# A change to a kernel

A Trainium2 kernel in raw Bass for eight cores. Each change is traced through the code before it is run; then its result is given, and at the end why.

## The inputs

From the reference program:

~~~python
D_MODEL = 1024
BATCH = 1
SEQ = 1024
DEPTH = 1
HEAD_DIM = 64
SWA_Q_HEADS = 8
SWA_KV_HEADS = 2
SWA_GROUP = SWA_Q_HEADS // SWA_KV_HEADS
WINDOW = 128
BLOCK = 128
FOX_HEADS = 8
ROPE_THETA = 10000.0
SWA_Q_W = SWA_Q_HEADS * HEAD_DIM
SWA_KV_W = SWA_KV_HEADS * HEAD_DIM
FOX_W = FOX_HEADS * HEAD_DIM
MIX_WIDTH = SWA_Q_W + FOX_W
IN_PROJ_W = SWA_Q_W + 2 * SWA_KV_W + 3 * FOX_W + FOX_HEADS
PEER_HEADS = 8
PEER_N_KEYS = 128
PEER_N_EXPERTS = PEER_N_KEYS ** 2
PEER_QUERY_DIM = 256
PEER_HALF = PEER_QUERY_DIM // 2
PEER_TOPK = 16
PEER_CHUNK = 128
PLE_DIM = 256
RMS_EPS = 1e-6
kernel_name = "hymba_swa_fox_peer_layer"
_drawn_inputs = setup_inputs
def setup_inputs(seed: int = 0) -> dict:
    key = jax.random.key(seed)
    ks = jax.random.split(key, 20)
    f32 = jnp.float32
    D = D_MODEL
    def nrm(k, shape, scale):
        return jax.random.normal(k, shape, f32) * scale
    def gain(k, shape):
        return 1.0 + 0.02 * jax.random.normal(k, shape, f32)
    return {
        "x": jax.random.normal(ks[0], (BATCH, SEQ, D), f32),
        "p": jax.random.normal(ks[1], (DEPTH, BATCH, SEQ, PLE_DIM), f32),
        "norm_mix_g": gain(ks[2], (DEPTH, D)),
        "w_in": nrm(ks[3], (DEPTH, D, IN_PROJ_W), D ** -0.5),
        "b_forget": jax.random.uniform(ks[4], (DEPTH, FOX_HEADS), f32, 1.0, 4.0),
        "sinks": nrm(ks[5], (DEPTH, SWA_Q_HEADS), 0.5),
        "g_out_a": gain(ks[6], (DEPTH, SWA_Q_W)),
        "g_out_b": gain(ks[7], (DEPTH, FOX_W)),
        "w_out": nrm(ks[8], (DEPTH, MIX_WIDTH, D), MIX_WIDTH ** -0.5),
        "norm_ffn_g": gain(ks[9], (DEPTH, D)),
        "w_query": nrm(ks[10], (DEPTH, D, PEER_HEADS * PEER_QUERY_DIM), D ** -0.5),
        "sub_keys": nrm(ks[11], (DEPTH, 2, PEER_N_KEYS, PEER_HALF), PEER_HALF ** -0.5),
        "expert_u": nrm(ks[12], (DEPTH, PEER_N_EXPERTS, D), D ** -0.5),
        "expert_v": nrm(ks[13], (DEPTH, PEER_N_EXPERTS, D), PEER_HEADS ** -0.5),
        "norm_ple_g": gain(ks[14], (DEPTH, D)),
        "w_ple_gate": nrm(ks[15], (DEPTH, D, D), D ** -0.5),
        "w_ple_proj": nrm(ks[16], (DEPTH, PLE_DIM, D), PLE_DIM ** -0.5),
        "norm_final_g": gain(ks[17], (D,)),
    }
def setup_inputs(seed=0):
    import zlib
    import numpy as np
    out = dict(_drawn_inputs(seed))
    spreads = {}
    factors = {'sinks': 7.428,
     'g_out_a': 10.719,
     'g_out_b': 11.135,
     'norm_ffn_g': 10.625,
     'norm_ple_g': 64.0,
     'norm_final_g': 8.299}
    for name, (base, spread) in spreads.items():
        noise = np.random.default_rng([zlib.crc32(name.encode()), seed]).standard_normal(out[name].shape)
        drawn = base * np.exp(spread * noise) if base else spread * noise
        out[name] = __import__('jax').numpy.asarray(drawn.astype(out[name].dtype))
    for name, factor in factors.items():
        out[name] = (out[name] * factor).astype(out[name].dtype)
    return out
~~~

## The kernel

This version passes the check below. Parts that the changes do not touch are left out, as marked.

~~~python
from contextlib import ExitStack
import numpy as np
import concourse.bass as bass
from concourse import mybir
F32 = mybir.dt.float32
F32R = mybir.dt.float32r
BF16 = mybir.dt.bfloat16
U32 = mybir.dt.uint32
ACT = mybir.ActivationFunctionType
ALU = mybir.AluOpType
AX = mybir.AxisListType
NCORES = 8
P = 128
T = 1024
NB = T // P
# ... lines 16 to 18 left out
HALF = 512
HEAD = 64
SWA_HEADS, SWA_KV, FOX_HEADS = 8, 2, 8
PAIRS = 4
# ... lines 23 to 29 left out
PEER_HEADS, KEYS, TOPK = 8, 128, 16
SEL = PEER_HEADS * TOPK
# ... lines 32 to 34 left out
LOWEST = -3.4e38
SCALE = HEAD ** -0.5
def spread(ap, at, n):
    shape = list(ap.shape)
    return ap.unsqueeze(at).broadcast_to(shape[:at] + [n] + shape[at:])
def joined(ap):
    return ap.rearrange("p a b -> p (a b)")
class Tools:
    def __init__(self, nc):
        self.nc, self.held = nc, []
    def sem(self, name):
        self.held.append(self.nc.alloc_semaphore(name=name))
        return self.held[-1]
    def sems(self, name, n):
        return [self.sem(f"{name}{s}") for s in range(n)]
    def recycle(self):
        self.nc.clear_and_free_semaphores(self.held)
        self.nc.all_engine_barrier()
        self.held = []
    def sb(self, ctx, name, shape, dt=F32, side="left"):
        return ctx.enter_context(self.nc.sbuf_tensor(name, shape, dt, side=side))
    def ps(self, ctx, name, shape, dt=F32):
        return ctx.enter_context(self.nc.psum_tensor(name, shape, dt))
class Chain:
# ... lines 59 to 66 stand in the diff
    pe.matmul(out, lhs_hi, rhs_lo, start=False, stop=False)
    return pe.matmul(out, lhs_lo, rhs_hi, start=False, stop=last)
class Pieces:
    VALUES, QUERIES, KEYS = range(0, DC), range(DC, 2 * DC), range(2 * DC, 2 * DC + PAIRS)
    N = KEYS.stop
    RAW, SLOTS = 5, 3
    def __init__(self, tl, first, ctx, d):
        self.d = d
        self.hi = tl.sb(ctx, "piece_hi", [P, self.SLOTS, D], F32R, "right")
        self.lo = tl.sb(ctx, "piece_lo", [P, self.SLOTS, D], F32R, "right")
        self.gain = tl.sb(ctx, "piece_gain", [P, DC], F32, "right")
        self.gain_loaded = tl.sem("piece_gain_loaded")
        self.loaded = first.sems("piece_loaded", self.N - 1) + [tl.sem("piece_last_loaded")]
# ... lines 80 to 113 left out
    def gain_keys(self, pool, p):
        pool.wait_ge(self.loaded[p], 16)
        rows = self.held(p).rearrange("p (k f) -> p k f", k=DC)
        pool.tensor_tensor(rows, rows, spread(self.gain[:], 2, P), ALU.mult).then_inc(self.gained, 1)
    def split_hi(self, act, p):
# ... lines 119 to 121 left out
        if p in self.KEYS:
            act.wait_ge(self.gained, p - self.KEYS.start + 1)
            act.copy(self.parts(p)[0], self.held(p)).then_inc(self.hi_ready, 1)
        else:
            act.mul(self.parts(p)[0], self.held(p), self.row_gain(p)).then_inc(self.hi_ready, 1)
    def split_lo(self, engine, p):
        hi, lo = self.parts(p)
        engine.wait_ge(self.hi_ready, p + 1)
        if p in self.KEYS:
            q = engine.tensor_tensor(lo, self.held(p), hi.bitcast(F32), ALU.subtract)
        else:
            q = engine.scalar_tensor_tensor(out=lo, in0=self.held(p), scalar=self.row_gain(p), in1=hi.bitcast(F32),
                                            op0=ALU.mult, op1=ALU.subtract)
        q.then_inc(self.last_lo_ready if p == self.N - 1 else self.lo_ready, 1)
def keep_fox_values(dve, v, rstd, t, product):
    return dve.tensor_scalar(v[:, t, V_FOX:V_KEEP].rearrange("p (n w) -> p n w", n=2),
                             product[:, V_FOX:2 * HALF - V_FOX].rearrange("p (n w) -> p n w", n=2)[:, :, 0:V_PART],
                             rstd[:, t:t + 1], None, ALU.mult)
def values_and_queries(nc, tl, d, const, banks, h, v, swa_k, queries, xt_hi, xt_lo, rstd, pieces):
# ... lines 141 to 143 left out
    PARTS = [slice(n * DC // 2, (n + 1) * DC // 2) for n in range(2)]
# ... lines 145 to 149 left out
    with ExitStack() as ctx:
# ... lines 151 to 169 left out
        rstd_ready = tl.sem("mix_rstd_ready")
# ... lines 171 to 177 left out
        def cols(i):
            return slice(ORDER[i] * P, (ORDER[i] + 1) * P)
# ... lines 180 to 230 left out
        def _(act):
            def hi(i):
                act.wait_ge(xt_loaded[i], 16)
                act.copy(xt_hi[:, :, cols(i)], xt_in[:, i % XT]).then_inc(hi_ready, 1)
            def hi_part(i, part):
                act.wait_ge(xt_part_loaded[part * len(TOGETHER) + i], 16)
                act.copy(xt_hi[:, PARTS[part], cols(i)], xt_in[:, i, PARTS[part]]).then_inc(hi_ready, 1)
            def stats(i):
# ... lines 239 to 242 left out
                act.activation(square[:, i % 2, :], source(i), ACT.Square,
                               accum_out=ssq[:, t:t + 1]).then_inc(squared, 1)
                act.wait_ge(squared, i + 1)
                act.activation(root[:, t:t + 1], ssq[:, t:t + 1], ACT.Sqrt, scale=1.0 / D,
# ... lines 247 to 276 left out
            for p in pieces.KEYS[:pieces.SLOTS]:
                pieces.split_hi(act, p)
        @block.vector
        def _(dve):
# ... lines 281 to 288 left out
            def invert(i):
                t = ORDER[i]
                dve.wait_ge(rooted, i + 1)
                dve.reciprocal(rstd[:, t:t + 1], root[:, t:t + 1]).then_inc(rstd_ready, 1)
            def keep(i):
                o = out[turn_of(i) % OUTS]
                t = ORDER[i]
                dve.wait_ge(rstd_ready, i + 1)
                dve.wait_ge(out_ready, i + 1)
                if t >= PREV:
                    dve.tensor_scalar(v[:, t, 0:V_FOX], o[:, 0, 0:V_FOX], rstd[:, t:t + 1], None, ALU.mult)
                    dve.tensor_scalar(swa_k[:, t - PREV, :], o[:, 1, V_PART:V_PART + P], rstd[:, t:t + 1], None, ALU.mult)
                keep_fox_values(dve, v, rstd, t, joined(o)).then_inc(out_read, 1)
# ... lines 302 to 332 left out
            dve.tensor_scalar(queries[:], joined(out[Q_TURN % OUTS]), rstd[:, OWN:OWN + 1], None, ALU.mult) \
                .then_inc(out_read, 1)
            split(pieces.KEYS[:pieces.SLOTS])
            keep(NB - 2)
        @block.gpsimd
        def _(pool):
# ... lines 339 to 341 left out
            for p in pieces.KEYS[:pieces.SLOTS]:
                pieces.gain_keys(pool, p)
        @block.tensor
        def _(pe):
# ... lines 346 to 363 left out
            def own_queries():
                bank_free(Q_TURN)
                for k in range(DC):
                    pieces.wait_split(pe, DC + k)
                    w = pieces.parts(DC + k)
                    for n in range(2):
                        now = slice(n * HALF, (n + 1) * HALF)
                        q = three_passes(pe, out[Q_TURN % OUTS][:, n, :], xt_hi[:, k, cols(0)], xt_lo[:, k, cols(0)],
                                         w[0][:, now], w[1][:, now], k == 0, k == DC - 1)
# ... lines 373 to 383 left out
def keys_and_decay(nc, tl, ctx, d, const, banks, xt_hi, xt_lo, rstd, v, swa_k, queries, pieces, att, scratch):
# ... lines 385 to 397 left out
    z, z_neg, neg_abs, e, soft, low, log_f, after = (
        tl.sb(ctx, f"kd_{n}", [P, NB, FOX_HEADS])
        for n in ("z", "z_neg", "neg_abs", "e", "soft", "low", "log_f", "after"))
# ... lines 401 to 416 left out
    step = tl.sem("kd_step")
# ... lines 418 to 438 left out
    def halves(u):
        return slice(u * HEAD, (u + 1) * HEAD)
# ... lines 441 to 455 left out
    def keep_head_hi(act, c, u):
        act.copy(att["fox_k"][2 * c + u][halves(u), :], keys_f32[halves(u), :]).then_inc(hi_read, 1)
# ... lines 458 to 476 left out
        for rows, n, part in ((att["key_rows"], 0, key_hi), (att["key_rows"], 1, key_lo),
                              (query_rows, 2, query_hi), (query_rows, 3, query_lo)):
# ... lines 479 to 481 left out
    def scalar(act):
# ... lines 483 to 494 left out
        act.copy(rstd_row[:, 0:HALF], turned[:, 0].rearrange("p c t -> p (c t)")).then_inc(row_ready, 1)
# ... lines 496 to 498 left out
        act.copy(token_sums[:], total[:, 0, 0:NB * FOX_HEADS]).then_inc(sums_kept, 1)
        act.wait_ge(turned_ready, 1)
        for kind in (FOX, SWA):
            for u in range(2):
                for to in range(2):
                    q = act.mul(heads_of(kind, "hi", u, to), turned[halves(u), kind, :, :], SCALE)
# ... lines 505 to 507 left out
    def gpsimd(pool):
        pool.memset(head_pick[:], 0.0).then_inc(pick_cleared, 1)
        pool.wait_ge(rstd_split, 1)
        for part, of in ((rstd_diag_hi, rstd_hi), (rstd_diag_lo, rstd_lo)):
            pool.tensor_tensor(part[:], spread(const["ident"][:], 1, NB), spread(of[:].bitcast(F32), 2, P), ALU.mult) \
# ... lines 513 to 520 left out
        pool.tensor_tensor(att["fox_rows"][:], spread(query_rows[:].bitcast(F32), 1, FOX_HEADS),
                           spread(head_pick[:], 2, P), ALU.mult).then_inc(masked, 1)
    def vector(dve):
        chain = Chain(dve, step)
        def scale(c):
# ... lines 526 to 528 left out
            dve.tensor_tensor(keys_f32[:], joined(out[c % 2][:]), rstd_row[:], ALU.mult) \
                .then_inc(scaled_ready, 1)
        def rotate(x, heads, block_of, to):
# ... lines 532 to 534 left out
            for s in range(2):
                now = slice(s * HEAD // 2, (s + 1) * HEAD // 2)
                dve.tensor_tensor(part[:, :, s, :], view[:, :, 1 - s, :], spread(sin[:, block_of, now], 1, heads),
                                  ALU.mult)
            chain.step(dve.tensor_tensor(straight[:, to, 0:n].rearrange("p (g f) -> p g f", g=heads),
                                         x.rearrange("p (g f) -> p g f", g=heads),
                                         spread(cos[:, block_of, :], 1, heads), ALU.mult))
            dve.tensor_tensor(x, straight[:, to, 0:n], partner[:, to, 0:n], ALU.add).then_inc(rotated, 1)
        keep_fox_values(dve, v, rstd, VALUES_ORDER[-1], joined(banks["turned"][:]))
        chain.step(dve.tensor_copy(rstd_hi[:], rstd[:]))
        dve.tensor_tensor(rstd_lo[:], rstd[:], rstd_hi[:].bitcast(F32), ALU.subtract).then_inc(rstd_split, 1)
        dve.tensor_copy(att["ident16"][:], const["ident"][:])
        dve.wait_ge(small_loaded, 16 * N_SMALL)
        chain.step(dve.tensor_tensor(z[:], v[:, :, V_FORGET:V_KEEP], spread(bias[:], 1, NB), ALU.add))
        dve.tensor_scalar(low[:], z[:], 0.0, None, ALU.min)
        chain.step(dve.tensor_scalar(z_neg[:], z[:], -1.0, None, ALU.mult))
# ... lines 551 to 553 left out
        chain.step(dve.tensor_tensor(log_f[:], low[:], soft[:], ALU.subtract))
        chain.step(dve.memset(after[:, OWN, :], 0.0))
        for t in reversed(range(OWN)):
            w = dve.tensor_tensor(after[:, t, :], after[:, t + 1, :], log_f[:, t + 1, :], ALU.add)
            if t:
                chain.step(w)
# ... lines 560 to 563 left out
        scale(0)
# ... lines 565 to 568 left out
        dve.tensor_scalar(att["neg_sinks"][:], att["sinks"][:], -1.0, None, ALU.mult)
        scale(1)
        dve.wait_ge(summed, 1)
        chain.step(dve.tensor_tensor(sums[:], joined(total[0:FOX_HEADS, :, :]), key_mask[:], ALU.add))
        chain.step(dve.tensor_copy(key_hi[:], sums[:]))
        chain.step(dve.tensor_tensor(key_lo[:], sums[:], key_hi[:].bitcast(F32), ALU.subtract))
        own = slice(OWN * P, T)
        dve.tensor_scalar(query_hi[:], key_hi[:, own].bitcast(F32), -1.0, None, ALU.mult)
        dve.tensor_scalar(query_lo[:], key_lo[:, own].bitcast(F32), -1.0, None, ALU.mult).then_inc(parts_ready, 1)
        dve.wait_ge(turned_ready, 1)
        for kind in (FOX, SWA):
            dve.wait_ge(q_hi_ready, (FOX, SWA).index(kind) + 1)
            for u in range(2):
                for to in range(2):
                    q = dve.scalar_tensor_tensor(out=heads_of(kind, "lo", u, to), in0=turned[halves(u), kind, :, :],
                                                 scalar=SCALE, in1=heads_of(kind, "hi", u, u).bitcast(F32),
                                                 op0=ALU.mult, op1=ALU.subtract)
        q.then_inc(q_ready, 1)
        keep_lo(dve, 1)
        scale(2)
# ... lines 589 to 597 left out
        scale(3)
    def tensor(pe):
        def keys(c):
            p = pieces.KEYS[c]
            w = pieces.parts(p)
            pieces.wait_split(pe, p)
            if c >= 2:
                pe.wait_ge(scaled_ready, c - 1)
            for n in range(2):
                now = slice(n * HALF, (n + 1) * HALF)
                for k in range(DC):
                    rows = slice(k * P, (k + 1) * P)
                    q = three_passes(pe, out[c % 2][:, n, :], w[0][:, rows], w[1][:, rows],
                                     xt_hi[:, k, now], xt_lo[:, k, now], k == 0, k == DC - 1)
            q.then_inc(pieces.used, 1)
        keys(0)
# ... lines 614 to 621 left out
        keys(1)
        pe.wait_ge(logs_ready, 1)
        in_block = total[:, 0, 0:NB * FOX_HEADS]
        pe.matmul(in_block, later[:], joined(log_f[:]), start=True, stop=False)
        pe.matmul(in_block, ones[:].bitcast(F32), joined(after[:]), start=False, stop=True).then_inc(token_summed, 1)
# ... lines 627 to 636 left out
        keys(2)
# ... lines 638 to 642 left out
        keys(3)
    sems = {"small_loaded": (small_loaded, 16 * N_SMALL), "keys": lo_read, "scaled": scaled_ready, "masked": masked,
# ... lines 645 to 648 left out
def attention(nc, tl, ctx, const, v, att, ready, keep_last, keys_used, banks, mixed, h, w, loaded, norms, ahead):
# ... lines 650 to 679 left out
    act_t, halves = norms["act_t"], [slice(n * HALF, (n + 1) * HALF) for n in range(2)]
    product_of = (banks["wide"], banks["y"])
    OUT = 0
# ... lines 683 to 690 left out
    def vector(dve):
        def maximum(u, c):
# ... lines 693 to 695 left out
            if u in FOX:
                dve.tensor_reduce(neg_max[:, u:u + 1], joined(fox_s[u][:]), AX.X, ALU.max,
                                  negate=True).then_inc(max_ready[u], 1)
                return
            dve.tensor_reduce(neg_cap[:], swa_s[:], AX.X, ALU.max, negate=True).then_inc(capped, 1)
# ... lines 701 to 711 left out
        def take(u, c):
# ... lines 713 to 718 left out
            dve.tensor_tensor(total[:], row_sum[:, 2:4], sink_e[:], ALU.add).then_inc(totalled, 1)
# ... lines 720 to 726 left out
        for c in range(PAIRS):
# ... lines 728 to 738 left out
            dve.tensor_tensor(mixed[:, fox_at:fox_at + 2 * HEAD].rearrange("p (h d) -> p h d", d=HEAD),
                              o[:, 0:2, :], spread(inv[:, 0:2], 2, HEAD), ALU.mult)
            swa = mixed[:, 0:SWA_HEADS * HEAD].rearrange("p (u c d) -> p u c d", u=2, d=HEAD)
            dve.tensor_tensor(swa[:, :, c, :], o[:, 2:4, :], spread(inv[:, 2:4], 2, HEAD),
                              ALU.mult).then_inc(o_read, 1)
        dve.wait_ge(loaded["row_gains"], 16)
        dve.wait_ge(mixed_turned, 2)
        for i, k in enumerate(LATE[2:]):
            q = dve.tensor_scalar(act_t[:, k, :], turned_at(len(EARLY) + 2 + i), w["row_gains"][:, OUT, k:k + 1], None,
                                  ALU.mult)
        q.then_inc(act_t_ready[1], 1)
        dve.wait_ge(norms["rooted"], 1)
        dve.reciprocal(norms["rstd"][:, OUT, 0:2], norms["root"][:, OUT, 0:2]).then_inc(norms["rstd_ready"], 1)
        dve.wait_ge(norms["rstd_ready"], 1)
        for n in range(2):
            for g in range(2):
                dve.wait_ge(norms["wide_ready"], 2 * n + g + 1)
                q = dve.scalar_tensor_tensor(out=h[:, halves[n]], in0=product_of[g][:, n, :],
                                             scalar=norms["rstd"][:, OUT, g:g + 1], in1=h[:, halves[n]],
                                             op0=ALU.mult, op1=ALU.add)
# ... lines 759 to 762 left out
    def scalar(act):
        for c in range(PAIRS):
            for u in FOX:
# ... lines 766 to 769 left out
                act.activation(fox_p[:, u, :], joined(fox_s[u][:]), ACT.Exp, bias=neg_max[:, u:u + 1],
                               accum_out=row_sum[:, u:u + 1]).then_inc(prob[u], 1)
# ... lines 772 to 780 left out
            for g in range(2):
                q = act.activation(swa_p[:, g, :], swa_s[:, g, :], ACT.Exp,
                                   bias=neg_max[:, 2 + g:3 + g], accum_out=row_sum[:, 2 + g:3 + g])
            q.then_inc(prob[SWA], 1)
        act.wait_ge(loaded["row_gains"], 16)
        for part, chunks in enumerate((EARLY, LATE[:2])):
            act.wait_ge(mixed_turned, part + 1)
            for i, k in enumerate(chunks):
                q = act.mul(act_t[:, k, :], turned_at(len(EARLY) * part + i), w["row_gains"][:, OUT, k:k + 1])
# ... lines 790 to 793 left out
        for n in range(2):
            act.activation(norms["square"][:, n, :], mixed[:, halves[n]], ACT.Square,
                           accum_out=norms["ssq"][:, OUT, n:n + 1]).then_inc(norms["squared"], 1)
        act.wait_ge(norms["squared"], 2)
        act.activation(norms["root"][:, OUT, 0:2], norms["ssq"][:, OUT, 0:2], ACT.Sqrt, scale=1.0 / HALF,
                       bias=const["eps"][:, 0:1]).then_inc(norms["rooted"], 1)
    def tensor(pe):
        def score(u, c):
# ... lines 802 to 814 left out
            pe.wait_ge(ready["keys"], 2 * c + u + 1)
            for n in range(2):
                now = slice(n * HALF, (n + 1) * HALF)
                out = fox_s[u][:, n, :]
                for part in ("fox_q_hi", "fox_q_lo"):
                    pe.matmul(out, att[part][:, head, :], att["fox_k"][head][:, now],
# ... lines 821 to 824 left out
                q = pe.matmul(out, att["fox_rows"][:, head, :], att["key_rows"][:, now], start=False, stop=True)
# ... lines 826 to 910 left out
def rest(nc, tl, ctx, d, const, h, banks, norms, mixed, ple, w, loaded, stored, out_dram):
    GROUP = 8
    GROUPS = SEL // GROUP
    DIAGS = GROUP
    U_HOME, U_LATER, V_HOME = GROUP, GROUP, PEER_HEADS
    U_RING = U_HOME + U_LATER
    U_SHRINKS = SEL - 2 * TOPK
    GATE_SPLIT = [range(DC // 2), range(DC // 2, DC)]
    GATE_LO_AFTER = (3, GROUP + 3)
    SPLIT = range(SEL - GROUP, SEL)
    WHOLE = range(SPLIT.start)
    ident, eps = const["ident"], const["eps"]
    square, ssq, mean, root, rstd, act_t = (norms[n] for n in ("square", "ssq", "mean", "root", "rstd", "act_t"))
    squared, rooted, rstd_ready, wide_ready, projected, h_ready, h_step = (
        norms[n] for n in ("squared", "rooted", "rstd_ready", "wide_ready", "projected", "h_ready", "h_step"))
# ... lines 926 to 930 left out
    scores = tl.sb(choosing, "scores", [P, PEER_HEADS, 2, KEYS])
# ... lines 932 to 935 left out
    best = tl.sb(ctx, "best", [P, PEER_HEADS, TOPK])
# ... lines 937 to 941 left out
    iota = tl.sb(ctx, "iota", [P, TOPK])
    top_v = tl.sb(ctx, "top_v", [P, 2, TOPK])
    top_p = tl.sb(ctx, "top_p", [P, 2, TOPK], U32)
    left = tl.sb(ctx, "left", [P, 2, KEYS])
    pair_sum = tl.sb(ctx, "pair_sum", [P, TOPK, TOPK])
    pair_left = tl.sb(ctx, "pair_left", [P, TOPK * TOPK])
    neg_best = tl.sb(ctx, "neg_best", [P, PEER_HEADS])
    place = tl.sb(ctx, "place", [P, TOPK], U32)
    digit_u = tl.sb(ctx, "digit_u", [P, 2, TOPK], U32)
    pick = tl.sb(ctx, "pick", [P, 2, TOPK, TOPK])
    key = tl.sb(ctx, "key", [P, 2, TOPK])
    expert = tl.sb(ctx, "expert", [P, SEL], U32)
    expert_half = tl.sb(ctx, "expert_half", [P, 2, TOPK], U32)
    gate_e = tl.sb(ctx, "gate_e", [P, PEER_HEADS, TOPK])
    gate_sum = tl.sb(ctx, "gate_sum", [P, PEER_HEADS])
    gate_inv = tl.sb(ctx, "gate_inv", [P, PEER_HEADS])
# ... lines 958 to 963 left out
    u_slots = [*(u_home[:, n, :] for n in range(U_HOME)), *(u_later[:, n, :] for n in range(U_LATER))]
    v_spare = tl.sb(ctx, "v_spare", [P, 2, D])
    v_slots = [*(v_spare[:, n, :] for n in range(2)), scaled[:], w["gain_ffn"][:], *(v_home[:, n, :] for n in range(V_HOME)),
               *(w["ple_proj"][:, n, :] for n in range(2)), joined(act_t[:]), mixed[:]]
    V_RING = len(v_slots)
    V_EARLY = 4
    LAG, LAG_EARLY = V_RING, V_RING + GROUP
    CATCH_UP = range(SEL // 2, SEL // 2 + 2 * GROUP)
    def v_issued(j):
        if j >= CATCH_UP.stop:
            return j - LAG + 1
# ... lines 975 to 981 stand in the diff
        return (j // U_RING if j < U_SHRINKS else U_SHRINKS // U_RING + (j - U_SHRINKS) // U_LATER) + 1
    def v_row(j, cols=slice(0, D)):
        return v_slots[j % V_RING][:, cols]
    product = tl.sb(ctx, "product", [P, 2, D], BF16)
    dot = tl.sb(ctx, "dot", [P, SEL])
    gelu = tl.sb(ctx, "gelu", [P, SEL])
    coef = tl.sb(ctx, "coef", [P, SEL])
# ... lines 989 to 994 stand in the diff
    OUT_COLS = [GATE_COLS[0], slice(GATE_COLS[0].stop, D)]
    gained = mixed[:, OUT_COLS[0]]
    gate_out = [wide[:, 0, 0:3 * P], wide[:, 1, 0:3 * P], s_bank[0][:, 0:2 * P]]
    iota_loaded = tl.sem("iota_loaded")
    ple_out = tl.sem("ple_out")
    ple_ready = tl.sem("ple_ready")
    mean_ready = tl.sem("mean_ready")
    scaled_ready = tl.sems("scaled_ready", 2)
    turned_ready = norms["turned_ready"]
    act_t_ready = tl.sems("act_t_ready", 2)
    q_ready = tl.sem("q_ready")
    query_ready = tl.sem("query_ready")
# ... lines 1007 to 1012 stand in the diff
    gate_inv_ready = tl.sem("gate_inv_ready")
    gate_ready = tl.sem("gate_ready")
    u_loaded = tl.sems("u_loaded", U_RING)
    v_loaded = tl.sems("v_loaded", V_RING)
    v_half_loaded = tl.sems("v_half_loaded", len(SPLIT))
    dotted = tl.sem("dotted")
    gelu_ready = tl.sem("gelu_ready")
    coef_ready = tl.sem("coef_ready")
    diag_ready = tl.sem("diag_ready")
    summed = tl.sem("summed")
# ... lines 1023 to 1031 left out
    OUT, FFN, PLE_NORM, LAST = range(4)
    halves = [slice(n * HALF, (n + 1) * HALF) for n in range(2)]
    SCORE_AFTER = {1: (0, 1), **{i: (i - 1,) for i in range(3, 2 * PEER_HEADS)}}
    SCORE_AFTER[2 * PEER_HEADS - 1] = (2 * PEER_HEADS - 2, 2 * PEER_HEADS - 1)
    def sync(sp):
        sp.dma_start(w["gate"][:], d["w_ple_gate"].rearrange("(k p) d -> p k d", p=P)).then_inc(loaded["ple_gate"], 16)
        def load_query(c):
            sp.dma_start(w["query"][1][:, c], d["w_query"][PEER_HEADS + c]).then_inc(loaded["query"][2 + c // 4], 16)
# ... lines 1040 to 1044 left out
        for c in range(PEER_HEADS):
            if c not in projected_first:
                load_query(c)
        for n in range(2):
            sp.wait_ge(scaled_ready[n], 1)
            sp.dma_start(out_dram[:, OUT_COLS[n]], scaled[:, OUT_COLS[n]]).then_inc(stored, 16)
        sp.wait_ge(stored, 32)
    def gpsimd(pool):
        def gather(rows, table, index, arrived):
            pool.indirect_dma_start(out=rows, out_offset=None, in_=table,
                                    in_offset=bass.IndirectOffsetOnAxis(ap=index, axis=0)).then_inc(arrived, 16)
# ... lines 1056 to 1062 stand in the diff
            if j >= U_RING:
                pool.wait_ge(dotted, j - (U_RING if j < U_SHRINKS else U_LATER) + 1)
            gather(u_slots[u_slot(j)], d["expert_u"][:, :], expert[:, j:j + 1], u_loaded[u_slot(j)])
        def v_whole(i):
            if i == V_EARLY - 1:
                pool.wait_ge(xn_ready, 1)
            if i == V_EARLY:
                pool.wait_ge(q_ready, 2 * PEER_HEADS)
                pool.wait_ge(ple_out, 1)
            if i >= V_RING:
                pool.wait_ge(summed, i - V_RING + 1)
            gather(v_row(i), v_table, expert[:, i:i + 1], v_loaded[i % V_RING])
        def v_half(j, n):
            if n == 0:
                pool.wait_ge(summed, j - V_RING + 1)
            at = j % TOPK
# ... lines 1079 to 1084 left out
        for i in range(SEL - LAG, WHOLE.stop):
            v_whole(i)
        pool.wait_ge(experts_ready, 2 * PEER_HEADS + 1)
# ... lines 1088 to 1091 left out
        pool.tensor_tensor(gained, h[:, OUT_COLS[0]], w["gain_final"][:, OUT_COLS[0]], ALU.mult) \
            .then_inc(gained_ready, 1)
    def scalar(act):
        done = [2]
        def squares(norm, n, src, cols):
            if done[0] >= 2:
                act.wait_ge(squared, done[0] - 1)
            act.activation(square[:, done[0] % 2, 0:cols.stop - cols.start], src[:, cols], ACT.Square,
                           accum_out=ssq[:, norm, n:n + 1]).then_inc(squared, 1)
            done[0] += 1
        def roots(norm):
            act.wait_ge(mean_ready, norm)
            act.activation(root[:, norm, 0:1], mean[:, norm:norm + 1], ACT.Sqrt, scale=1.0 / D,
                           bias=eps[:, 0:1]).then_inc(rooted, 1)
        def take_turned(i):
            act.wait_ge(turned_ready, 2 * (i - 1) + 1)
            for k in range(DC // 2):
                act.mul(act_t[:, k, :], turned[:, k, :], w["row_gains"][:, i, k:k + 1]).then_inc(act_t_ready[0], 1)
        for n in range(2):
            act.wait_ge(h_ready, n + 1)
            squares(FFN, n, h, halves[n])
            if n == 0:
                take_turned(1)
        roots(FFN)
        for i in range(2 * PEER_HEADS):
            act.wait_ge(q_ready, i + 1)
            if i >= 2:
# ... lines 1119 to 1131 stand in the diff
            act.activation(gelu[:, at], dot[:, at], ACT.Gelu).then_inc(gelu_ready, 1)
        def diagonals(g):
            act.wait_ge(coef_ready, g + 1)
            for j in range(g * GROUP, (g + 1) * GROUP):
                if j >= DIAGS:
                    act.wait_ge(summed, j - DIAGS + 1)
                act.mul(diag[:, j % DIAGS, :], ident[:], coef[:, j:j + 1]).then_inc(diag_ready, 1)
        def gate_weights_hi(k):
            act.mul(w["gate_hi"][:, k, :], w["gate"][:, k, :], w["row_gains"][:, 2, k:k + 1]).then_inc(gate_hi_ready, 1)
        gate_exp(0)
        gate_exp(1)
        for i in range(PEER_HEADS):
            activate(2 * i)
            if i == 0:
                act.wait_ge(ple_out, 1)
                act.copy(ple[:], joined(wide[:])).then_inc(ple_ready, 1)
            if i == PEER_HEADS - 1:
# ... lines 1149 to 1152 left out
            if i == PEER_HEADS - 2:
# ... lines 1154 to 1157 left out
            if i + 2 < PEER_HEADS:
                gate_exp(i + 2)
            diagonals(2 * i + 1)
            if i == PEER_HEADS - 2:
# ... lines 1162 to 1164 left out
        for n in range(2):
            now = slice(n * DC // 2, (n + 1) * DC // 2)
            act.wait_ge(turned_ready, 2 + n + 1)
            act.copy(act_hi[:, now, :], turned[:, now, :]).then_inc(act_hi_ready, 1)
# ... lines 1169 to 1172 left out
        act.wait_ge(rstd_ready, PLE_NORM + 1)
        def sigmoid(n):
            act.wait_ge(wide_ready, 4 + n + 1)
            act.activation(xn[:, GATE_COLS[n]], gate_out[n], ACT.Sigmoid,
                           scale=rstd[:, PLE_NORM, 0:1]).then_inc(sig_ready, 1)
# ... lines 1178 to 1183 left out
        roots(LAST)
        act.wait_ge(gained_ready, 1)
        act.wait_ge(rstd_ready, LAST + 1)
        act.mul(scaled[:, OUT_COLS[0]], gained, rstd[:, LAST, 0:1]).then_inc(scaled_ready[0], 1)
    def vector(dve):
        chain = Chain(dve, step)
        def invert(norm, groups):
            dve.wait_ge(rooted, norm + 1)
            dve.reciprocal(rstd[:, norm, 0:groups], root[:, norm, 0:groups]).then_inc(rstd_ready, 1)
            dve.wait_ge(rstd_ready, norm + 1)
        def whole_norm(norm, parts=2):
# ... lines 1195 to 1243 stand in the diff
                q = dve.tensor_scalar(expert_half[:, n, :], expert[:, SEL - TOPK:SEL], 2.0, float(n), ALU.mult, ALU.add)
            q.then_inc(experts_ready, 1)
        def gates(i):
            dve.wait_ge(gate_e_ready, i + 1)
            dve.reciprocal(gate_inv[:, i:i + 1], gate_sum[:, i:i + 1]).then_inc(gate_inv_ready, 1)
            dve.wait_ge(gate_inv_ready, i + 1)
            dve.tensor_scalar(gate[:, i * TOPK:(i + 1) * TOPK], gate_e[:, i, :], gate_inv[:, i:i + 1], None,
                              ALU.mult).then_inc(gate_ready, 1)
        def coefs(g):
            at = slice(g * GROUP, (g + 1) * GROUP)
            dve.wait_ge(gelu_ready, g + 1)
            dve.wait_ge(gate_ready, g * GROUP // TOPK + 1)
            dve.tensor_tensor(coef[:, at], gelu[:, at], gate[:, at], ALU.mult).then_inc(coef_ready, 1)
        def gate_weights_lo(k):
            dve.wait_ge(gate_hi_ready, k + 1)
            dve.scalar_tensor_tensor(out=w["gate_lo"][:, k, :], in0=w["gate"][:, k, :],
                                     scalar=w["row_gains"][:, 2, k:k + 1], in1=w["gate_hi"][:, k, :].bitcast(F32),
                                     op0=ALU.mult, op1=ALU.subtract).then_inc(gate_lo_ready, 1)
        def take_turned(i):
            dve.wait_ge(turned_ready, 2 * (i - 1) + 2)
            dve.tensor_tensor(act_t[:, DC // 2:DC, :], turned[:, DC // 2:DC, :],
                              spread(w["row_gains"][:, i, DC // 2:DC], 2, P), ALU.mult).then_inc(act_t_ready[1], 1)
        take_turned(1)
        whole_norm(FFN)
        dve.wait_ge(loaded["gains"], 32)
        dve.wait_ge(h_ready, 2)
# ... lines 1270 to 1276 stand in the diff
                j = i * TOPK + k
                dve.wait_ge(u_loaded[u_slot(j)], 16 * u_uses(j))
                if j >= 2:
                    dve.wait_ge(dotted, j - 1)
# ... lines 1281 to 1296 stand in the diff
            coefs(2 * i)
        coefs(GROUPS - 1)
        def split_lo(n):
            now = slice(n * DC // 2, (n + 1) * DC // 2)
            dve.wait_ge(act_hi_ready, n + 1)
            dve.tensor_tensor(act_lo[:, now, :], turned[:, now, :], act_hi[:, now, :].bitcast(F32),
                              ALU.subtract).then_inc(act_lo_ready, 1)
        dve.wait_ge(coef_ready, GROUPS)
        h_chain = Chain(dve, h_step)
        h_chain.n = 2
        def add_row(j, n):
            return dve.scalar_tensor_tensor(out=h[:, halves[n]], in0=v_row(j, halves[n]), scalar=coef[:, j:j + 1],
                                            in1=h[:, halves[n]], op0=ALU.mult, op1=ALU.add)
        def add_sum(n):
            return dve.tensor_tensor(h[:, halves[n]], h[:, halves[n]], y[:, n, :], ALU.add)
        for n, j in enumerate(SPLIT):
            if n == SUMS_AT:
                dve.wait_ge(summed, WHOLE.stop)
                add_sum(1)
                h_chain.step(add_sum(0))
            dve.wait_ge(v_loaded[j % V_RING], 16 * (j // V_RING + 1))
            if j < SPLIT[-1]:
                h_chain.step(add_row(j, 0))
            else:
                add_row(j, 0).then_inc(h_ready, 1)
        for n, j in enumerate(SPLIT):
            dve.wait_ge(v_half_loaded[n], 16)
            if j < SPLIT[-1]:
                h_chain.step(add_row(j, 1))
# ... lines 1326 to 1332 left out
        for n, cols in enumerate(GATE_COLS):
            dve.wait_ge(sig_ready, n + 1)
            dve.tensor_tensor(ple[:, cols], ple[:, cols], xn[:, cols], ALU.mult).then_inc(part_ready, 1)
            dve.wait_ge(part_ready, n + 1)
            dve.tensor_tensor(h[:, cols], h[:, cols], ple[:, cols], ALU.add).then_inc(h_ready, 1)
        dve.wait_ge(h_ready, 4 + len(GATE_COLS))
        dve.scalar_tensor_tensor(out=product[:, 0, cols], in0=h[:, cols], scalar=1.0, in1=h[:, cols], op0=ALU.mult,
                                 op1=ALU.mult, accum_out=ssq[:, LAST, 2:3]).then_inc(last_squared, 1)
        dve.wait_ge(last_squared, 1)
        whole_norm(LAST, len(GATE_COLS))
        dve.scalar_tensor_tensor(out=scaled[:, OUT_COLS[1]], in0=h[:, OUT_COLS[1]], scalar=rstd[:, LAST, 0:1],
                                 in1=w["gain_final"][:, OUT_COLS[1]], op0=ALU.mult,
                                 op1=ALU.mult).then_inc(scaled_ready[1], 1)
    def tensor(pe):
# ... lines 1347 to 1350 left out
        def query_product(i, ks):
            pe.wait_ge(loaded["query"][i // 4], 16 if i < PEER_HEADS else 64)
            for k in ks:
                q = pe.matmul(q_out[i % 2], w["query"][i // PEER_HEADS][:, i % PEER_HEADS, k, :], act_t[:, k, :],
# ... lines 1355 to 1357 left out
        first, second = range(DC // 2), range(DC // 2, DC)
        for k in first:
# ... lines 1360 to 1362 left out
        turn(1, h)
        query_product(1, first)
        pe.wait_ge(act_t_ready[1], 1)
        for i in range(2):
            query_product(i, second)
        pe.wait_ge(loaded["keys"], 16)
        for i in range(1, 2 * PEER_HEADS):
            if i >= 2:
                pe.wait_ge(query_ready, i - 1)
                query_product(i, range(DC))
            for j in SCORE_AFTER.get(i, ()):
                pe.wait_ge(query_ready, j + 1)
                if j >= 2:
                    pe.wait_ge(scores_ready, j - 1)
                pe.matmul(s_out[j % 2], query[:, j % 2, :], w["keys"][:, j % 2, :],
                          start=True, stop=True).then_inc(s_ready, 1)
        pe.wait_ge(loaded["ple"], 32)
        for n in range(2):
            for k in range(PLE // P):
                q = pe.matmul(wide[:, n, :], w["p_t"][:, k, :], w["ple_proj"][:, k, halves[n]],
                              start=(k == 0), stop=(k == PLE // P - 1))
        q.then_inc(ple_out, 1)
        for j in WHOLE:
            pe.wait_ge(diag_ready, j + 1)
            pe.wait_ge(v_loaded[j % V_RING], 16 * (j // V_RING + 1))
            for n in range(2):
                q = pe.matmul(y[:, n, :], diag[:, j % DIAGS, :], v_row(j, halves[n]), start=(j == 0),
                              stop=(j == WHOLE[-1]))
# ... lines 1391 to 1408 left out
        for g in range(len(GATE_COLS)):
            by_hi(g, first)
        pe.wait_ge(act_lo_ready, 1)
        for g in range(len(GATE_COLS)):
            by_lo(g, first)
# ... lines 1414 to 1447 left out
def program(nc, d, out):
    with ExitStack() as top:
        tl = Tools(nc)
# ... lines 1451 to 1454 left out
        loaded = {n: nc.alloc_semaphore(name=f"{n}_loaded")
                  for n in ("row_gains", "gains", "ple", "out", "keys", "ple_gate")}
# ... lines 1457 to 1467 left out
        first = Tools(nc)
        pieces = Pieces(tl, first, acts, d)
        rstd = tl.sb(att_ctx, "rstd_mix", [P, NB])
        values_and_queries(nc, first, d, const, banks, h, v, swa_k, queries, xt_hi, xt_lo, rstd, pieces)
        first.recycle()
# ... lines 1473 to 1499 left out
        keys, ready, keep_last = keys_and_decay(nc, tl, keys_ctx, d, const, banks, xt_hi, xt_lo, rstd, v, swa_k, queries,
# ... lines 1501 to 1510 left out
        w["keys"] = tl.sb(late, "sub_keys", [P, 2, KEYS], F32, "right")
        norms = {n: tl.sb(late, n, shape, dt, "right") for n, shape, dt in (
            ("act_t", [P, DC, P], F32), ("square", [P, 2, HALF], BF16), ("ssq", [P, 4, 3], F32), ("mean", [P, 4], F32),
            ("root", [P, 4, 2], F32), ("rstd", [P, 4, 2], F32))}
        query_a = tl.sb(late, "w_query", [P, PEER_HEADS, DC, P], F32, "right")
        query_b = tl.sb(late, "w_out_then_query", [P, PEER_HEADS, DC, P], F32, "right")
# ... lines 1517 to 1519 left out
        norms.update({n: tl.sem(n) for n in ("squared", "rooted", "rstd_ready", "wide_ready", "projected", "turned_ready",
                                             "h_ready", "h_step")})
        attend = attention(
            nc, tl, att_ctx, const, v, att, ready, keep_last, (pieces.used, DC + PAIRS), banks, mixed, h, w, loaded, norms,
            [(w["row_gains"][:], d["row_gains"][:, :, :], loaded["row_gains"]),
             (w["out"], d["w_out"].rearrange("(k p) d -> p k d", p=P), loaded["out"]),
             *((w[g][:], d[g].partition_broadcast(P), loaded["gains"]) for g in ("gain_ffn", "gain_final")),
             (w["keys"][:], d["sub_keys"].rearrange("c p k -> p c k"), loaded["keys"]),
# ... lines 1528 to 1532 left out
        in_turn(nc, keys, attend, rest(nc, tl, late, d, const, h, banks, norms, mixed, ple, w, loaded, stored, out))
# ... lines 1534 to 1570 left out
def constants():
    row = np.arange(ROWS)
    return {
        "ident": np.eye(P, dtype=np.float32),
        "iota": np.arange(TOPK, dtype=np.float32),
# ... lines 1576 to 1585 left out
    before = np.where((k > q) & (core > 0), 0.0, NEG)
# ... lines 1587 to 1593 left out
def kernel(**inputs):
# ... lines 1595 to 1600 left out
    for core in range(NCORES):
        order = [(core + 1 + t) % NB for t in range(NB)]
        own = slice(core * P, (core + 1) * P)
# ... lines 1604 to 1614 left out
~~~

## The check

Each version is built for the chip and then run in the instruction-level simulator with its race detector on. The run must end, and the outputs must be finite and agree with the reference within bounds. A version can fail by a data race, a semaphore race, a deadlock, NaN or inf, wrong values, a read of memory that it has not written, or a refusal by the build. The simulator fills memory that was never written with NaN and refuses most reads of bytes that still belong to an earlier tile.

## Change 1, to the kernel above

~~~diff
--- before.py
+++ after.py
@@ -59,8 +59,12 @@
     def __init__(self, engine, sem):
         self.engine, self.sem, self.n = engine, sem, 0
     def step(self, instruction):
+        self.mark(instruction)
+        self.marked()
+    def mark(self, instruction):
         self.n += 1
         instruction.then_inc(self.sem, 1)
+    def marked(self):
         self.engine.wait_ge(self.sem, self.n)
 def three_passes(pe, out, lhs_hi, lhs_lo, rhs_hi, rhs_lo, first=True, last=True):
     pe.matmul(out, lhs_hi, rhs_hi, start=first, stop=False)
@@ -975,7 +979,7 @@
         if j in CATCH_UP:
             n = j - CATCH_UP.start + 1
             return CATCH_UP.start - LAG_EARLY + n + n // 2
-        return max(j - LAG_EARLY + 1, min(j - LAG + 1, V_EARLY), 0)
+        return max(j - LAG_EARLY + 1, min(j - LAG + 1, V_EARLY), int(j >= 0))
     def u_slot(j):
         return j % U_RING if j < U_SHRINKS else U_HOME + j % U_LATER
     def u_uses(j):
@@ -989,6 +993,7 @@
     q_out = [x[:, 0, 0:P] for x in (wide, y)]
     s_bank = [banks["small"][:, s, :] for s in range(2)]
     s_out = [b[:, 0:KEYS] for b in s_bank]
+    CHOOSE_PARTS, SCORES_FROM = 19, 8
     SUMS_AT = len(SPLIT) - 2
     STAY_WARM = 8
     GATE_COLS = [slice(0, 3 * P), slice(3 * P, 6 * P), slice(6 * P, D)]
@@ -1007,6 +1012,7 @@
     s_ready = tl.sem("s_ready")
     scores_ready = tl.sem("scores_ready")
     step = tl.sem("step")
+    first_pair_ready = tl.sem("first_pair_ready")
     experts_ready = tl.sem("experts_ready")
     best_ready = tl.sem("best_ready")
     gate_e_ready = tl.sem("gate_e_ready")
@@ -1056,7 +1062,9 @@
         v_table = d["expert_v"][:, :]
         v_half_table = v_table.rearrange("n (s f) -> (n s) f", s=2)
         def u_row(j):
-            if j % GROUP == 0:
+            if j == 0:
+                pool.wait_ge(first_pair_ready, 1)
+            elif j == 1 or j % GROUP == 0:
                 pool.wait_ge(experts_ready, j // GROUP + 1)
             if j == U_HOME:
                 pool.wait_ge(q_ready, PEER_HEADS)
@@ -1119,13 +1127,14 @@
                 act.wait_ge(s_ready, i - 1)
             act.copy(query[:, i % 2, :], q_out[i % 2]).then_inc(query_ready, 1)
             for j in SCORE_AFTER.get(i, ()):
-                act.wait_ge(rstd_ready, FFN + 1)
                 act.wait_ge(s_ready, j + 1)
-                act.mul(scores[:, j // 2, j % 2, :], s_out[j % 2], rstd[:, FFN, 0:1]).then_inc(scores_ready, 1)
+                if j == 0:
+                    act.wait_ge(first_pair_ready, 1)
+                act.copy(scores[:, j // 2, j % 2, :], s_out[j % 2]).then_inc(scores_ready, 1)
         def gate_exp(i):
             act.wait_ge(best_ready, i + 1)
             act.activation(gate_e[:, i, :], best[:, i, :], ACT.Exp, bias=neg_best[:, i:i + 1],
-                           accum_out=gate_sum[:, i:i + 1]).then_inc(gate_e_ready, 1)
+                           scale=rstd[:, FFN, 0:1], accum_out=gate_sum[:, i:i + 1]).then_inc(gate_e_ready, 1)
         def activate(g):
             at = slice(g * GROUP, (g + 1) * GROUP)
             act.wait_ge(dotted, (g + 1) * GROUP)
@@ -1195,49 +1204,101 @@
             dve.wait_ge(squared, 2 * norm + 2)
             dve.tensor_reduce(mean[:, norm:norm + 1], ssq[:, norm, 0:parts], AX.X, ALU.add).then_inc(mean_ready, 1)
             invert(norm, 1)
-        def experts(i, first, bits):
+        def digits(first, bits):
             now = slice(first, first + 8)
-            n = 1 << bits
             dve.tensor_scalar(digit_u[:, 0, now], place[:, now], bits, None, ALU.logical_shift_right)
-            chain.step(dve.tensor_scalar(digit_u[:, 1, now], place[:, now], n - 1, None, ALU.bitwise_and))
-            chain.step(dve.tensor_tensor(pick[:, :, now, 0:n], spread(digit_u[:, :, now], 3, n),
+            chain.mark(dve.tensor_scalar(digit_u[:, 1, now], place[:, now], (1 << bits) - 1, None, ALU.bitwise_and))
+        def picks(first, bits):
+            now, n = slice(first, first + 8), 1 << bits
+            chain.mark(dve.tensor_tensor(pick[:, :, now, 0:n], spread(digit_u[:, :, now], 3, n),
                                          spread(spread(iota[:, 0:n], 1, 8), 1, 2), ALU.is_equal))
-            chain.step(dve.tensor_tensor(pick[:, :, now, 0:n], pick[:, :, now, 0:n], spread(top_p[:, :, 0:n], 2, 8),
+        def picked(first, bits):
+            now, n = slice(first, first + 8), 1 << bits
+            chain.mark(dve.tensor_tensor(pick[:, :, now, 0:n], pick[:, :, now, 0:n], spread(top_p[:, :, 0:n], 2, 8),
                                          ALU.mult))
-            chain.step(dve.tensor_reduce(key[:, :, now], pick[:, :, now, 0:n], AX.X, ALU.add))
-            dve.scalar_tensor_tensor(out=expert[:, i * TOPK + first:i * TOPK + first + 8], in0=key[:, 0, now],
+        def keys(first, bits):
+            now, n = slice(first, first + 8), 1 << bits
+            chain.mark(dve.tensor_reduce(key[:, :, now], pick[:, :, now, 0:n], AX.X, ALU.add))
+        def experts(i, first, known=0):
+            now = slice(first + known, first + 8)
+            dve.scalar_tensor_tensor(out=expert[:, i * TOPK + now.start:i * TOPK + now.stop], in0=key[:, 0, now],
                                      scalar=float(KEYS), in1=key[:, 1, now], op0=ALU.mult,
                                      op1=ALU.add).then_inc(experts_ready, 1)
-        def choose(i):
-            dve.wait_ge(scores_ready, 2 * i + 2)
-            s = [scores[:, i, c, :] for c in range(2)]
-            for c in range(2):
-                q = dve.max(top_v[:, c, 0:8], s[c])
-            chain.step(q)
+        few = pair_left[:, 0:64]
+        def top_keys(i, s):
             for c in range(2):
                 dve.max_index(top_p[:, c, 0:8], top_v[:, c, 0:8], s[c])
-            few = pair_left[:, 0:64]
-            chain.step(dve.tensor_tensor(few.rearrange("p (a b) -> p a b", a=8), spread(top_v[:, 0, 0:8], 2, 8),
+            chain.mark(dve.tensor_tensor(few.rearrange("p (a b) -> p a b", a=8), spread(top_v[:, 0, 0:8], 2, 8),
                                          spread(top_v[:, 1, 0:8], 1, 8), ALU.add))
-            chain.step(dve.max(best[:, i, 0:8], few))
-            chain.step(dve.max_index(place[:, 0:8], best[:, i, 0:8], few))
-            experts(i, 0, 3)
+        def choose(i, part):
+            if part:
+                chain.marked()
+            s = [scores[:, i, c, :] for c in range(2)]
+            if part == 0:
+                dve.wait_ge(scores_ready, 2 * i + 2)
+                for c in range(2):
+                    q = dve.max(top_v[:, c, 0:8], s[c])
+                chain.mark(q)
+            elif part == 1:
+                top_keys(i, s)
+            elif part == 2:
+                chain.mark(dve.max(best[:, i, 0:8], few))
+            elif part == 3:
+                chain.mark(dve.max_index(place[:, 0:8], best[:, i, 0:8], few))
+            elif part == 4:
+                digits(0, 3)
+            elif part == 5:
+                picks(0, 3)
+            elif part == 6:
+                picked(0, 3)
+            elif part == 7:
+                keys(0, 3)
+            elif part == 8:
+                experts(i, 0, int(i == 0))
+                for c in range(2):
+                    q = dve.match_replace(left[:, c, :], top_v[:, c, 0:8], s[c], LOWEST)
+                chain.mark(q)
+            elif part == 9:
+                for c in range(2):
+                    q = dve.max(top_v[:, c, 8:16], left[:, c, :])
+                chain.mark(q)
+            elif part == 10:
+                for c in range(2):
+                    dve.max_index(top_p[:, c, 8:16], top_v[:, c, 8:16], left[:, c, :])
+                chain.mark(dve.tensor_tensor(pair_sum[:], spread(top_v[:, 0, :], 2, TOPK),
+                                             spread(top_v[:, 1, :], 1, TOPK), ALU.add))
+            elif part == 11:
+                chain.mark(dve.match_replace(pair_left[:], best[:, i, 0:8], joined(pair_sum[:]), LOWEST))
+            elif part == 12:
+                chain.mark(dve.max(best[:, i, 8:16], pair_left[:]))
+            elif part == 13:
+                chain.mark(dve.max_index(place[:, 8:16], best[:, i, 8:16], pair_left[:]))
+            elif part == 14:
+                digits(8, 4)
+            elif part == 15:
+                picks(8, 4)
+            elif part == 16:
+                picked(8, 4)
+            elif part == 17:
+                keys(8, 4)
+            else:
+                experts(i, 8)
+                dve.tensor_scalar(neg_best[:, i:i + 1], best[:, i, 0:1], rstd[:, FFN, 0:1], -1.0, ALU.mult,
+                                  ALU.mult).then_inc(best_ready, 1)
+        def choose_first():
             for c in range(2):
-                q = dve.match_replace(left[:, c, :], top_v[:, c, 0:8], s[c], LOWEST)
+                dve.wait_ge(s_ready, c + 1)
+                q = dve.max(top_v[:, c, 0:8], s_out[c])
             chain.step(q)
-            for c in range(2):
-                q = dve.max(top_v[:, c, 8:16], left[:, c, :])
-            chain.step(q)
-            for c in range(2):
-                dve.max_index(top_p[:, c, 8:16], top_v[:, c, 8:16], left[:, c, :])
-            flat = joined(pair_sum[:])
-            chain.step(dve.tensor_tensor(pair_sum[:], spread(top_v[:, 0, :], 2, TOPK),
-                                         spread(top_v[:, 1, :], 1, TOPK), ALU.add))
-            chain.step(dve.match_replace(pair_left[:], best[:, i, 0:8], flat, LOWEST))
-            chain.step(dve.max(best[:, i, 8:16], pair_left[:]))
-            chain.step(dve.max_index(place[:, 8:16], best[:, i, 8:16], pair_left[:]))
-            experts(i, 8, 4)
-            dve.tensor_scalar(neg_best[:, i:i + 1], best[:, i, 0:1], -1.0, None, ALU.mult).then_inc(best_ready, 1)
+            top_keys(0, s_out)
+            chain.marked()
+            dve.scalar_tensor_tensor(out=expert[:, 0:1], in0=top_p[:, 0, 0:1], scalar=float(KEYS), in1=top_p[:, 1, 0:1],
+                                     op0=ALU.mult, op1=ALU.add).then_inc(first_pair_ready, 1)
+            chain.mark(dve.max(best[:, 0, 0:8], few))
+            for part in range(3, CHOOSE_PARTS):
+                if part == SCORES_FROM:
+                    dve.wait_ge(scores_ready, 2)
+                choose(0, part)
         def half_experts():
             dve.wait_ge(experts_ready, 2 * PEER_HEADS)
             for n in range(2):
@@ -1270,7 +1331,9 @@
         dve.scalar_tensor_tensor(out=xn[:], in0=h[:], scalar=rstd[:, FFN, 0:1], in1=w["gain_ffn"][:],
                                  op0=ALU.mult, op1=ALU.mult).then_inc(xn_ready, 1)
         dve.wait_ge(iota_loaded, 16)
-        choose(0)
+        choose_first()
+        for part in range(CHOOSE_PARTS):
+            choose(1, part)
         dve.wait_ge(xn_ready, 1)
         for i in range(PEER_HEADS):
             for k in range(TOPK):
@@ -1281,16 +1344,14 @@
                 dve.scalar_tensor_tensor(out=product[:, j % 2, :], in0=u_slots[u_slot(j)], scalar=1.0,
                                          in1=xn[:], op0=ALU.mult, op1=ALU.mult,
                                          accum_out=dot[:, j:j + 1]).then_inc(dotted, 1)
-                if k == GROUP - 1:
-                    if i == 0:
-                        choose(1)
-                    else:
-                        coefs(2 * i - 1)
+                if i + 2 < PEER_HEADS:
+                    for part in range(CHOOSE_PARTS * k // TOPK, CHOOSE_PARTS * (k + 1) // TOPK):
+                        choose(i + 2, part)
+                if i and k == GROUP - 1:
+                    coefs(2 * i - 1)
                 if i == PEER_HEADS - 1 and k in GATE_LO_AFTER:
                     for g in GATE_SPLIT[GATE_LO_AFTER.index(k)]:
                         gate_weights_lo(g)
-            if i + 2 < PEER_HEADS:
-                choose(i + 2)
             if i + 2 == PEER_HEADS - 1:
                 half_experts()
             gates(i)
~~~

### Trace

1. The hunks in order:
   - `Chain.step` becomes `mark` (n += 1, `then_inc`) plus `marked` (wait n).
   - `v_issued` floor becomes `int(j >= 0)` (Pool gather order, `v_spare`, `v_loaded`).
   - Constants `CHOOSE_PARTS, SCORES_FROM = 19, 8`.
   - New semaphore `first_pair_ready`.
   - `u_row`: j = 0 waits `first_pair_ready`; j = 1 and multiples of 8 wait `experts_ready`.
   - ACT: drops the `rstd_ready` wait, adds a `first_pair_ready` wait at j = 0, copies unscaled scores, and `gate_exp` gains scale `rstd`.
   - DVE: `experts` is split into `digits`, `picks`, `picked`, `keys`, `experts`; `choose(i, part)` has 19 parts; `choose_first` reads `s_out` in PSUM; `neg_best` is multiplied by `rstd`.
   - DVE main loop: heads 0 and 1 are chosen first, head i+2 inside head i, and `coefs(2i-1)` follows the parts.

2. Chain. `step` is `mark` then `marked`: the same increment and the same wait value. Other `Chain` users call only `step`. With split use, does a later mark intervene before the wait? Each part 0 to 17 marks exactly once and the next part begins with `chain.marked()`, waiting for the latest n. Part 18 marks nothing and part 0 waits nothing. The waits are exact totals, so no increment can stand in for another.

3. `v_issued`. j = -1: max(-24, min(-16, 4), 0) = 0. j = 0: 1. j = 15: max(-8, 0, 1) = 1. j = 16: 1. j = 17: 2. j = 19: 4. j = 28: 5. It never decreases, and later values match the old ones. Row 0 of V now goes out near U row 0, with no wait of its own: `v_row(0)` is `v_spare[:, 0]`. The loop that calls it is left out; the -1 value fits a difference of successive counts. Could `v_spare` still hold the live query weights, as `U_HOME`'s wait suggests for the later U slots? `v_spare` is its own `tl.sb` allocation, not a view of `query_a` or `query_b`, and all three are held open together in `late`, so live weights cannot share it. Attention tenants are finished: the index depends on `s_ready`, hence on PE, on ACT's squares of `h`, and on DVE's `h_ready` waits. The index `expert[:, 0:1]` is written before `first_pair_ready`. `v_whole(3)` keeps its `xn_ready` wait and `v_whole(4)` its `ple_out` wait.

4. `u_row` waits. j = 0 reads only column 0. j = 1 waits `experts_ready` 1, given by `experts(0, 0, int(i == 0))`, which writes expert columns 1 to 7. j = 8 waits 2 (head 0, part 18), j = 16 waits 3 (head 1, part 8), j = 120 waits 16. Is column 0 rewritten under the gather? With known = 1, `now` is slice(1, 8) and the destination is 1:8; column 0 stays untouched.

5. ACT and PSUM around `s_out`. PE writes j = 0 after `query_ready` 1 and j = 1 after `query_ready` 2. ACT makes both query copies before its wait on `first_pair_ready`. DVE waits `s_ready` 1 and 2 and then reads both with `max` and `max_index`. Can ACT read the same bank at the same time, which the Trainium skill's PSUM page says is an error even for two reads? ACT's copy of j = 0 waits `first_pair_ready`, which comes from the DVE instruction after `chain.marked()`, itself after the last `max_index`; the VectorE queue is strict FIFO. The copy of j = 1 follows on ACT. DVE later reads only SBUF `scores`.
   Can PE overwrite? j = 2 waits `scores_ready` 1 and j = 3 waits 2, and both copies lie behind DVE's reads. PE's j = 1 write while DVE reads s_out[0] is in the other 2 KiB slot if `small` has 512 columns per slot; its declaration is left out, but the original alternated PE and ACT over these two slots in the same way.

6. Is there a cycle ACT to DVE to ACT? Before `choose_first` DVE waits for `turned_ready`, `squared`, `rooted`, its own `rstd_ready`, `h_ready`, gains, iota. ACT issues its squares, `take_turned(1)` and `roots(FFN)` before its query loop. DVE then needs only `s_ready` 2, from ACT's query copies 0 and 1, which precede the blocked copy. `scores_ready` 2 is waited only at part 8, after `first_pair_ready` was given. No cycle.

7. Legality of the PSUM reads. `max` has one PSUM input. `max_index` has `top_v` in SBUF and scores in PSUM, a single PSUM tensor. The first pair's `scalar_tensor_tensor` reads two SBUF U32 operands on all partitions from the same start, and top_p*128 + top_p is below 2^14, exact in fp32. The scale pointer on ACTIVATE is allowed beside the bias pointer.

8. Data hazards in the parts. Part 1 reads `top_v` after part 0's mark. Part 2 reads `few`; part 3 reads `best` 0:8; part 4 `place`; 5 `digit_u`; 6 `pick`; 7 `pick`; 8 `key`; 9 `left`; 10 `top_v` 8:16; 11 `pair_sum`; 12 `pair_left`; 13 `best` 8:16; 14 `place`; 15 to 18 as before. Each has the preceding mark waited for. `top_p` 8:16 is written in part 10 and read in part 16. `few` aliases `pair_left`: part 1 of the next head writes it after part 13's mark was waited for in part 14. In `choose_first`, part 2 is replaced by `chain.mark(dve.max(best...))` and part 3 waits for it. Part 8 reads `scores` of head 0 after the wait for 2. The `key` columns read by parts 8 and 18 of one head are overwritten by parts 7 and 17 of the next, after `chain.marked()` has waited for marks given behind those reads.

9. Loop of parts. k = 0: range(0, 1); k = 5: range(5, 7); k = 15: range(17, 19). All 19 run once. In head 0 this chooses head 2 (waits `scores_ready` 6); in head 5, head 7 (waits 16). ACT fills scores with no further DVE dependence. `half_experts` runs after head 5, waiting `experts_ready` 16 = 2*8, met. It gives 17, which Pool's last wait uses.

10. ACT against DVE later. `gate_exp(1)` before `activate(0)` waits `best_ready` 2, now given before head 0's dots. `gate_exp(i + 2)` waits for i + 3, given at k = 15 of head i. `coefs(2i-1)` remains at k = 7, behind parts that need only scores. Pool's ring wait `dotted` j-15 is unchanged. No new cycle.

11. Removed `rstd_ready` wait: who protects ACT's new read of `rstd[:, FFN, 0:1]` in `gate_exp`? It waits `best_ready`, incremented by DVE after `invert` waited for its reciprocal. `neg_best` is a read of `rstd` with the same order.

12. Values. rstd is positive, so the ranking of unscaled scores is that of scaled ones. exp(rstd*best - rstd*best[0]) equals the former gate up to rounding. `max` sorts, so the best pair is (top 0, top 0) and `place[0]` is 0; column 0 is therefore the same expert. A tie with the next sum leaves index 0 first.

13. Weighing. No fault was found. The riskiest new access is DVE's direct read of `s_out` beside ACT and PE; it is closed by `act.wait_ge(first_pair_ready, 1)` and PE's `scores_ready` wait. The residue is the unseen Pool loop and the placement of `v_spare`. The forecast is a pass.

Verdict before the run: it passes the check (chance of passing: 86 in 100).

### Result

The version passed the check. It also gave the right result on a Trainium2 chip.

## Why change 1 passed

A near version failed with a data race:

~~~text
PsumBankConflict: PSUM bank conflict (core 0): Activation READ(small) and the earlier DVE READ(small) both use PSUM bank 6, partitions 0-31, and nothing orders them: the earlier instruction is DVE instruction #174 and engine Activation is only synchronized with DVE instructions through #171.
Prior Instruction I-1718 : DVE Max wait:S[s_ready]>=1 out=[dt.float32@top_v_set:[[32, 128], [1, 8]]] in=[dt.float32@small_set:[[1024, 128], [1, 128]]] 
Current Instruction I-1057 : ACT TensorCopy wait:S[s_ready]>=1 out=[dt.float32@scores_set:[[2048, 128], [1, 128]]] in=[dt.float32@small_set:[[1024, 128], [1, 128]]]  update:S[scores_ready]++1
~~~

From that version to this one:

~~~diff
--- before.py
+++ after.py
@@ -994,5 +994,5 @@
     s_bank = [banks["small"][:, s, :] for s in range(2)]
     s_out = [b[:, 0:KEYS] for b in s_bank]
-    CHOOSE_PARTS = 19
+    CHOOSE_PARTS, SCORES_FROM = 19, 8
     SUMS_AT = len(SPLIT) - 2
     STAY_WARM = 8
@@ -1129,4 +1129,6 @@
             for j in SCORE_AFTER.get(i, ()):
                 act.wait_ge(s_ready, j + 1)
+                if j == 0:
+                    act.wait_ge(first_pair_ready, 1)
                 act.copy(scores[:, j // 2, j % 2, :], s_out[j % 2]).then_inc(scores_ready, 1)
         def gate_exp(i):
@@ -1294,6 +1296,7 @@
                                      op0=ALU.mult, op1=ALU.add).then_inc(first_pair_ready, 1)
             chain.mark(dve.max(best[:, 0, 0:8], few))
-            dve.wait_ge(scores_ready, 2)
             for part in range(3, CHOOSE_PARTS):
+                if part == SCORES_FROM:
+                    dve.wait_ge(scores_ready, 2)
                 choose(0, part)
         def half_experts():
@@ -1433,6 +1436,4 @@
                 if j >= 2:
                     pe.wait_ge(scores_ready, j - 1)
-                if j == 2:
-                    pe.wait_ge(first_pair_ready, 1)
                 pe.matmul(s_out[j % 2], query[:, j % 2, :], w["keys"][:, j % 2, :],
                           start=True, stop=True).then_inc(s_ready, 1)
~~~

The easiest place to break is head 0's pair of score products, j = 0 and j = 1. DVE now reads `s_out[c]` directly in PSUM through `dve.max` and `dve.max_index`, while ACT copies the same banks to `scores`. In the near version both engines waited only on `s_ready`. Its message names DVE `Max` and ACT `TensorCopy`, each with `S[s_ready]>=1`, both reading `small` in bank 6, with ACT synchronized only through DVE #171 while the read is #174. Two reads are enough: the Trainium skill's PSUM page says any two engines on one bank and quadrant at once collide, reads included.

This version adds `act.wait_ge(first_pair_ready, 1)` at j == 0. That semaphore is given by the `expert[:, 0:1]` instruction after `chain.marked()`. The marked `tensor_tensor` follows both `max_index` reads on DVE's in-order queue, so all PSUM reads are over. The j = 1 copy stands behind the j = 0 copy on ACT.

The near version's PE wait on `first_pair_ready` at j == 2 can go. PE's own `pe.wait_ge(scores_ready, j - 1)` needs 1 there, and the ACT copy that gives it now follows DVE's reads.

No cycle arises: DVE needs only `s_ready` 2 before `first_pair_ready`, and ACT's two query copies precede its new wait.

The trace in hindsight. The forecast was right. Step 5 decided it, naming both the read-against-read conflict and the closing wait. Two statements are false. Step 5: "DVE waits `s_ready` 1 and 2 and then reads both": the loop waits 1, reads `s_out[0]`, then waits 2 and reads `s_out[1]`. Step 10: "ring wait `dotted` j-15": that holds for j from 16 to 95; from 96 it is j-7. Neither changes the verdict. Step 5 left the slot size open; the message's partition stride of 1024 fp32 over two slots gives 512 each, one 2 KiB bank. Step 3 rested on Pool's left-out calling loop; the pass settles it for the simulator, and one correct chip run is consistent with it.

To carry over. When an engine starts reading a PSUM bank directly that another engine also reads, check for an ordering between the two readers, not only between each reader and the TensorE writer, and check that the new wait does not block what the first reader needs.
